# A change to a kernel

A Trainium2 kernel in raw Bass. Each change is traced through the code before it is run; then its result is given, and at the end why.

## The inputs

From the reference program:

~~~python
D_MODEL = 2048
BATCH = 1
SEQ = 256
DEPTH = 2
N_MIXERS = 2
N_ATTN_LAYERS = (DEPTH + N_MIXERS - 1) // N_MIXERS
N_POOL_LAYERS = DEPTH // N_MIXERS
HEAD_DIM = 64
N_HEADS = D_MODEL // HEAD_DIM
N_KV_HEADS = N_HEADS // 8
GQA_GROUP = N_HEADS // N_KV_HEADS
WINDOW = 128
BLOCK = WINDOW
N_BUCKETS = 32
MAX_DISTANCE = 128
POOL_WINDOWS = (2, 4, 8, 16)
N_POOL_GROUPS = len(POOL_WINDOWS)
POOL_GROUP_DIM = D_MODEL // N_POOL_GROUPS
D_FF = 5632
CONV_WIDTH = 3
EPS = 1e-6
NEG_INF = -1e30
kernel_name = "hybrid_swa_sink_pool_convffn"
_drawn_inputs = setup_inputs
def setup_inputs(seed: int = 0) -> dict:
    key = jax.random.key(seed)
    ks = jax.random.split(key, 16)
    f32 = jnp.float32
    qkv_out = (N_HEADS + 2 * N_KV_HEADS) * HEAD_DIM
    return {
        "x": jax.random.normal(ks[0], (BATCH, SEQ, D_MODEL), f32),
        "norm_mix": 1.0 + 0.05 * jax.random.normal(ks[1], (DEPTH, D_MODEL), f32),
        "norm_ffn": 1.0 + 0.05 * jax.random.normal(ks[2], (DEPTH, D_MODEL), f32),
        "rel_bias": 0.5 * jax.random.normal(ks[3], (N_HEADS, N_BUCKETS), f32),
        "attn_w_qkv": jax.random.normal(ks[4], (N_ATTN_LAYERS, D_MODEL, qkv_out), f32) * D_MODEL ** -0.5,
        "attn_q_gain": 1.0 + 0.05 * jax.random.normal(ks[5], (N_ATTN_LAYERS, HEAD_DIM), f32),
        "attn_k_gain": 1.0 + 0.05 * jax.random.normal(ks[6], (N_ATTN_LAYERS, HEAD_DIM), f32),
        "attn_sinks": 0.5 * jax.random.normal(ks[7], (N_ATTN_LAYERS, N_HEADS), f32),
        "attn_w_o": jax.random.normal(ks[8], (N_ATTN_LAYERS, N_HEADS * HEAD_DIM, D_MODEL), f32) * (N_HEADS * HEAD_DIM) ** -0.5,
        "pool_w": jax.random.normal(ks[9], (N_POOL_LAYERS, N_POOL_GROUPS, POOL_GROUP_DIM, POOL_GROUP_DIM), f32) * POOL_GROUP_DIM ** -0.5,
        "pool_scale": 1.0 + 0.05 * jax.random.normal(ks[10], (N_POOL_LAYERS, D_MODEL), f32),
        "ffn_w_up": jax.random.normal(ks[11], (DEPTH, D_MODEL, 2 * D_FF), f32) * D_MODEL ** -0.5,
        "ffn_conv_w": jax.random.normal(ks[12], (DEPTH, CONV_WIDTH, 2 * D_FF), f32) * CONV_WIDTH ** -0.5,
        "ffn_conv_b": 0.02 * jax.random.normal(ks[13], (DEPTH, 2 * D_FF), f32),
        "ffn_w_down": jax.random.normal(ks[14], (DEPTH, D_FF, D_MODEL), f32) * D_FF ** -0.5,
    }
def setup_inputs(seed=0):
    import zlib
    import numpy as np
    out = dict(_drawn_inputs(seed))
    spreads = {}
    factors = {'attn_q_gain': 4.557, 'attn_k_gain': 4.439, 'attn_sinks': 26.7, 'ffn_conv_b': 3.003}
    for name, (base, spread) in spreads.items():
        noise = np.random.default_rng([zlib.crc32(name.encode()), seed]).standard_normal(out[name].shape)
        drawn = base * np.exp(spread * noise) if base else spread * noise
        out[name] = __import__('jax').numpy.asarray(drawn.astype(out[name].dtype))
    for name, factor in factors.items():
        out[name] = (out[name] * factor).astype(out[name].dtype)
    return out
~~~

## The kernel

This version passes the check below. Parts that the changes do not touch are left out, as marked.

~~~python
from contextlib import ExitStack
import concourse.bass as bass
from concourse import mybir
F32 = mybir.dt.float32
F32R = mybir.dt.float32r
I32 = mybir.dt.int32
ALU = mybir.AluOpType
ACT = mybir.ActivationFunctionType
AX = mybir.AxisListType
ds = bass.ds
P = 128
SLOTS = 4
UNIT_K = 4
UNIT_N = 512
POOL_WINDOWS = (2, 4, 8, 16)
# ... lines 16 to 19 left out
BIAS_ROW = 3 * P
def build_trunk(nc, x_in, norm_mix, norm_ffn, rel_bias, w_qkv, q_gain, k_gain, sinks, w_o, w_pool,
                pool_scale, w_up, conv_w, conv_b, w_down, bucket_onehot, inv_count, out):
    T, D = x_in.shape[1], x_in.shape[2]
    DH = q_gain.shape[1]
    NH = sinks.shape[1]
    NB = rel_bias.shape[1]
    NKV = (w_qkv.shape[2] // DH - NH) // 2
    F = w_down.shape[1]
    KC = D // P
    FC = F // P
    TT = T // P
    DG = D // UNIT_N
    FG = F // UNIT_N
    PART = KC // UNIT_K
    WHOLE_PARTS = FG // PART
    LAST_PART = FG - WHOLE_PARTS * PART
    assert (T, TT, DG, NKV, KC, LAST_PART) == (256, 2, 4, 4, 16, 3) and NH == 8 * NKV and NH == NB == 32 and 2 * DH == P
    TURN_KV, TURN_Q0, TURN_WO = 0, 1, 1 + NKV
    TURN_FFN = [TURN_WO + DG, 0]
    PART_TURNS = 2 * PART + DG
    FFN_TURNS = WHOLE_PARTS * PART_TURNS + 2 * LAST_PART + DG * LAST_PART // UNIT_K
    TURN_POOL = TURN_FFN[0] + FFN_TURNS
    TURN_FFN[1] = TURN_POOL + 1
    TURNS = TURN_FFN[1] + FFN_TURNS
    PART_GROUPS = 2 * PART + DG
    FFN_GROUPS = WHOLE_PARTS * PART_GROUPS + 2 * LAST_PART + DG
    GROUP_FFN = [DG, DG + FFN_GROUPS + DG]
    GROUP_POOL = DG + FFN_GROUPS
    ITER_FFN = [0, FG]
# ... lines 50 to 55 stand in the diff
    down_v = [w_down[l].rearrange("(k p) n -> p k n", p=P) for l in range(2)]
    pool_v = [w_pool[0, g].rearrange("(k p) n -> p k n", p=P) for g in range(DG)]
    x_v = x_in[0].rearrange("(t p) d -> p t d", p=P)
    out_v = out[0].rearrange("(t p) d -> p t d", p=P)
    bias_rows_dram = nc.dram_tensor("bias_rows_dram", [NH, BIAS_ROW], F32)
# ... lines 61 to 69 left out
    x_t = place("x_t", [P, KC, T])
    h_hl = place("h_hl", [P, KC, 2 * T], F32R)
    g_at = place_at[0]
    g_hl = place("g_hl", [P, KC, 2 * T], F32R)
    raw = place("raw", [P, SLOTS, UNIT_K, UNIT_N])
    w_hi = place("w_hi", [P, SLOTS, UNIT_K, UNIT_N], F32R)
    w_lo = place("w_lo", [P, SLOTS, UNIT_K, UNIT_N], F32R)
    ident = place("ident", [P, P])
# ... lines 78 to 112 left out
    row_sum = place("row_sum", [P, 2, 4])
    sink_arg = place("sink_arg", [P, 2, 4])
    sink_exp = place("sink_exp", [P, 2, 4])
    row_den = place("row_den", [P, 2, 4])
    row_rinv = place("row_rinv", [P, 2, 4])
# ... lines 118 to 123 stand in the diff
    y_gate = place("y_gate", [P, 4, T])
    y_val = place("y_val", [P, 4, T])
    squares = place("squares", [P, 4, T])
    ssq_part = place("ssq_part", [P, T])
    ssq_local = place("ssq_local", [P, T])
    ssq_all = place("ssq_all", [P, T])
    ssq_mean = place("ssq_mean", [P, 2, T])
    rstd = place("rstd", [P, T])
    taps = place("taps", [P, 2, 4, 2 * FC])
    pool_inv = place("pool_inv", [P, DG, max(POOL_WINDOWS)])
    assert place_at[0] <= nc.sbuf_usable_end
    with ExitStack() as ctx:
        ps = ctx.enter_context(nc.psum_tensor("ps", [P, 8, UNIT_N], F32))
        def sem(name):
            return ctx.enter_context(nc.semaphore(name))
        raw_landed = [sem(f"raw_landed{s}") for s in range(SLOTS)]
        hi_split, lo_split, units_done = sem("hi_split"), sem("lo_split"), sem("units_done")
# ... lines 141 to 149 left out
        h_hi_ready, h_ready = sem("h_hi_ready"), sem("h_ready")
# ... lines 151 to 159 left out
        tail_copied, banks_added = sem("tail_copied"), sem("banks_added")
        x_added = sem("x_added")
        squared, ssq_reduced, ssq_local_ready, ssq_all_ready, token_scale = sem("squared"), sem("ssq_reduced"), sem("ssq_local_ready"), sem("ssq_all_ready"), sem("token_scale")
        pre_scaled, tap_mid, tap_prev, conv_done = sem("pre_scaled"), sem("tap_mid"), sem("tap_prev"), sem("conv_done")
        silu_done, gated, g_hi, g_lo = sem("silu_done"), sem("gated"), sem("g_hi"), sem("g_lo")
        taps_landed = sem("taps_landed")
        pool_inv_landed, pool_chain = sem("pool_inv_landed"), sem("pool_chain")
        out_turned, out_copied = sem("out_turned"), sem("out_copied")
# ... lines 168 to 170 left out
        def _(sp):
            for i in range(4):
                w = D // 4
                sp.dma_start(x_rows[:, :, i * w:(i + 1) * w], x_v[:, :, i * w:(i + 1) * w]).then_inc(x_landed[i], 16)
            def load(turn, slot, src, first=False):
                if not first:
                    sp.wait_ge(lo_split, SLOTS * turn + (slot + 1 - SLOTS))
                sp.dma_start(raw[:, slot], src).then_inc(raw_landed[slot], 16)
# ... lines 179 to 183 left out
            with sp.Fori(0, DG) as j:
                for kq in range(4):
                    load(TURN_WO + j, kq, wo_v[:, 4 * kq:4 * kq + 4, ds(j * UNIT_N, UNIT_N)])
            def load_up(layer, turn, f):
                for half in range(2):
# ... lines 189 to 210 stand in the diff
            for j in range(DG):
                sp.wait_ge(out_copied, j + 1)
                sp.dma_start(out_v[:, :, j * UNIT_N:(j + 1) * UNIT_N],
                             (y_gate if j % 2 == 0 else y_val)[:].rearrange("p a t -> p (a t)").rearrange(
                                 "p (t d) -> p t d", t=TT)).then_inc(out_stored[j % 2], 16)
            for b in range(2):
                sp.wait_ge(out_stored[b], 16 * (DG // 2))
        @block.gpsimd
        def _(pool):
            nc.gpsimd.memset(ident[:], 0.0).then_inc(ident_zero, 1)
            nc.gpsimd.memset(mirror[:], 0.0).then_inc(ident_zero, 1)
            pool.dma_start(gain_rows[0:2 * KC, :], norm_mix.rearrange("l (c p) -> (l c) p", p=P)).then_inc(params_landed, 16)
            pool.dma_start(gain_rows[2 * KC:4 * KC, :], norm_ffn.rearrange("l (c p) -> (l c) p", p=P)).then_inc(params_landed, 16)
            pool.dma_start(gain_rows[4 * KC:5 * KC, :], pool_scale[0].rearrange("(c p) -> c p", p=P)).then_inc(params_landed, 16)
# ... lines 225 to 243 left out
            def load_bias(g, half):
                src = bass.AP(tensor=bias_rows_dram, offset=(g * 8 + 4 * half) * BIAS_ROW,
# ... lines 246 to 255 left out
            pool.wait_ge(biased, 4 * NKV)
            pool.wait_ge(banks_added, 1)
            pool.dma_start(taps[:].rearrange("p l k c -> p (l k c)"), taps_dram.ap()[:, :]).then_inc(taps_landed, 16)
            pool.dma_start(pool_inv[:], inv_count.rearrange("g w -> (g w)").unsqueeze(0).broadcast_to(
                [P, DG * max(POOL_WINDOWS)])).then_inc(pool_inv_landed, 16)
            for n in range(3):
                pool.wait_ge(ssq_local_ready, (DG - 1) * (n + 1))
                if n:
                    pool.wait_ge(token_scale, RSQRT_STEPS * n)
                nc.gpsimd.partition_all_reduce(ssq_all[:], ssq_local[:], P, bass.bass_isa.ReduceOp.add).then_inc(ssq_all_ready, 1)
        @block.scalar
        def _(act):
            def copy_out(j):
                act.wait_ge(out_turned, j + 1)
# ... lines 270 to 276 stand in the diff
                    act.wait_ge(units_done, SLOTS * turn + (slot + 1 - SLOTS))
                nc.scalar.copy(w_hi[:, slot], raw[:, slot]).then_inc(hi_split, 1)
            def write_h_hi(chunks, gain_at):
                for k in chunks:
                    last = nc.scalar.activation(h_hl[:, k, 0:T], x_t[:, k, :], ACT.Identity, scale=gains[:, gain_at + k:gain_at + k + 1])
# ... lines 282 to 315 left out
            def attend(g, turn, last):
# ... lines 317 to 322 left out
                def exps(s):
                    b, lo = s % 2, P * (1 - s % 2)
# ... lines 325 to 330 left out
                def turned_out(s):
                    half, tt = divmod(s, 2)
# ... lines 333 to 364 left out
            def copy_tail(group, end_unit, banks):
                act.wait_ge(units_done, end_unit)
                act.wait_ge(banks_added, group)
                nc.scalar.copy(tail[:], ps[:, banks:banks + 4, T:2 * T]).then_inc(tail_copied, 1)
            def mlp_group(turn, group, it, chunk0):
                for s in range(SLOTS):
                    split_hi(turn + 1, s)
                copy_tail(group, SLOTS * turn + SLOTS, 0)
                split_hi(turn + 2, 0)
                split_hi(turn + 2, 1)
                act.wait_ge(conv_done, 2 * it + 1)
                nc.scalar.activation(y_gate[:], y_gate[:], ACT.Silu).then_inc(silu_done, 1)
                split_hi(turn + 2, 2)
                split_hi(turn + 2, 3)
# ... lines 379 to 407 stand in the diff
                            write_h_hi(range(4 * j, 4 * j + 4), KC)
                if layer == 0:
# ... lines 410 to 422 stand in the diff
            def split_lo(turn, slot):
                dve.wait_ge(hi_split, SLOTS * turn + (slot + 1))
                nc.vector.tensor_tensor(w_lo[:, slot], raw[:, slot], w_hi[:, slot].bitcast(F32), ALU.subtract).then_inc(lo_split, 1)
            def write_h_lo(j, gain_at, n):
                dve.wait_ge(h_hi_ready, n + 1)
                for k in range(4 * j, 4 * j + 4):
                    last = nc.vector.scalar_tensor_tensor(h_hl[:, k, T:2 * T], x_t[:, k, :], gains[:, gain_at + k:gain_at + k + 1],
                                                          h_hl[:, k, 0:T].bitcast(F32), ALU.mult, ALU.subtract)
                last.then_inc(h_ready, 1)
            def mean_rsqrt(total, count, v, r, done, at):
                n = [0]
                def then(ins):
                    n[0] += 1
                    ins.then_inc(done, 1)
# ... lines 437 to 481 left out
            for tt in range(TT):
                rows = q_rows[:, tt, :].rearrange("p (h r d) -> p r h d", h=NKV, r=2)
                for r in range(2):
                    last = nc.vector.scalar_tensor_tensor(
# ... lines 486 to 501 left out
            def attend(g, turn, last):
                nc.vector.tensor_copy(v_group[:], v_rows[:, :, ds(g, 1) if not last else slice(g, g + 1), :]).then_inc(v_group_ready, 1)
                def bias_and_max(s):
                    half, tt = divmod(s, 2)
                    b, lo = s % 2, P * (1 - tt)
# ... lines 507 to 536 left out
                def out_lo(s):
                    half, tt = divmod(s, 2)
                    c0 = 4 * g + 2 * half
                    chunks = ds(c0, 2) if not last else slice(c0, c0 + 2)
# ... lines 541 to 561 left out
            dve.wait_ge(sink_ready, 1)
            with dve.Fori(0, NKV - 1) as g:
                attend(g, TURN_Q0 + 1 + g, False)
            attend(NKV - 1, TURN_WO, True)
            def sum_squares(n):
# ... lines 567 to 572 stand in the diff
                    nc.vector.tensor_tensor(ssq_local[:], ssq_local[:], ssq_part[:], ALU.add).then_inc(ssq_local_ready, 1)
            def token_rsqrt(n):
                dve.wait_ge(ssq_all_ready, n + 1)
                mean_rsqrt(ssq_all[:], D, (ssq_mean[:, 0], ssq_mean[:, 1]), rstd[:], token_scale, n * RSQRT_STEPS)
            for j in range(DG):
                if j:
                    for s in range(SLOTS):
                        split_lo(TURN_WO + j + 1, s)
                dve.wait_ge(units_done, SLOTS * (TURN_WO + j + 1))
                x_group = x_t[:, 4 * j:4 * j + 4, :].rearrange("p c t -> p (c t)")
                nc.vector.tensor_tensor(x_group, x_group, ps[:, 2 * j:2 * j + 2, :].rearrange("p b n -> p (b n)"), ALU.add).then_inc(banks_added, 1)
# ... lines 584 to 596 stand in the diff
                def tap(k, c):
                    return taps[:, layer, k, ds(chunk0 + c, 1)]
                for c in range(4):
                    last = nc.vector.tensor_scalar(y[:, c, :], pre[:, c, :], tap(2, c), tap(3, c), ALU.mult, ALU.add)
                last.then_inc(tap_mid, 1)
                dve.wait_ge(tap_mid, n + 1)
                for c in range(4):
                    last = nc.vector.scalar_tensor_tensor(y[:, c, 1:T], pre[:, c, 0:T - 1], tap(1, c), y[:, c, 1:T], ALU.mult, ALU.add)
                last.then_inc(tap_prev, 1)
                dve.wait_ge(tap_prev, n + 1)
                for c in range(4):
                    last = nc.vector.scalar_tensor_tensor(y[:, c, 2:T], pre[:, c, 0:T - 2], tap(0, c), y[:, c, 2:T], ALU.mult, ALU.add)
                last.then_inc(conv_done, 1)
            def mlp_group(layer, turn, group, it, i, chunk0):
                for s in range(SLOTS):
                    split_lo(turn + 1, s)
                conv(layer, group, 0, 2 * it, y_gate, chunk0)
                for s in range(SLOTS):
                    split_lo(turn + 2, s)
                conv(layer, group + 1, 4, 2 * it + 1, y_val, chunk0 + FC)
                dve.wait_ge(conv_done, 2 * it + 2)
                dve.wait_ge(silu_done, it + 1)
# ... lines 619 to 690 stand in the diff
            pe.wait_ge(params_landed, 16 * 6)
            nc.tensor.transpose(ps[:, 0, 0:5 * KC], gain_rows[0:5 * KC, :], ident[0:5 * KC, 0:5 * KC])
            for l in range(2):
                at = 5 * KC if l == 0 else 0
                for k in range(4):
# ... lines 696 to 700 left out
            nc.tensor.matmul(ps[0:NH, 1, 8 * FC:8 * FC + P], table_p[0:NB, :], onehot[0:NB, :], start=True, stop=True).then_inc(params_turned, 1)
            for i in range(2 * DG):
                pe.wait_ge(x_landed[i // 2], 16)
                if i == 2 * DG - 2:
                    pe.wait_ge(params_ready, 2)
                    pe.wait_ge(bias_built, 1)
                for c in range(2):
                    for tt in range(TT):
                        last = nc.tensor.transpose(ps[:, (2 + i) % 8, c * T + tt * P:c * T + (tt + 1) * P],
                                                   x_rows[:, tt, (2 * i + c) * P:(2 * i + c + 1) * P], ident[:])
                last.then_inc(x_turned, 1)
            def turn_x(j):
# ... lines 713 to 719 stand in the diff
                for k in range(4):
                    c = 4 * kq + k
                    for tt in range(TT):
                        a_hi, a_lo = h_hl[:, c, tt * P:(tt + 1) * P], h_hl[:, c, T + tt * P:T + (tt + 1) * P]
                        o = ps[:, bank0 + tt, :]
                        nc.tensor.matmul(o, a_hi, w_hi[:, kq, k, :], start=(c == 0), stop=False)
# ... lines 726 to 743 stand in the diff
                    for c in range(4):
                        hi, lo = w_hi[:, slot, k, c * P:(c + 1) * P], w_lo[:, slot, k, c * P:(c + 1) * P]
                        both, left = ps[:, banks + c, :], ps[:, banks + c, 0:T]
                        a_both, a_hi = act_hl[:, chunk0 + k, :], act_hl[:, chunk0 + k, 0:T]
                        if ended and k == 3:
                            nc.tensor.matmul(left, lo, a_hi, start=False, stop=False)
                            last = nc.tensor.matmul(both, hi, a_both, start=False, stop=True)
                        else:
                            nc.tensor.matmul(both, hi, a_both, start=(first and k == 0), stop=False)
                            last = nc.tensor.matmul(left, lo, a_hi, start=False, stop=False)
                last.then_inc(units_done, 1)
            for kq in range(4):
                pe.wait_ge(h_ready, kq + 1)
# ... lines 757 to 764 left out
            def attend(g, turn, run_unit, last_group):
# ... lines 766 to 772 left out
                def scores(s):
                    half, tt = divmod(s, 2)
# ... lines 775 to 828 left out
                    run_unit(turn, 3)
            def q_unit(turn, kq):
                if kq == 0:
                    pe.wait_ge(q_ready, 2 * turn - 2 * TURN_Q0)
# ... lines 833 to 879 stand in the diff
def _bucket_onehot(n_buckets, window, max_distance=128):
    import numpy as np
    n = np.arange(window)[::-1]
    exact = n_buckets // 2
# ... lines 884 to 906 left out
~~~

## The check

Each version is built for the chip and then run in the instruction-level simulator with its race detector on. The run must end, and the outputs must be finite and agree with the reference within bounds. A version can fail by a data race, a semaphore race, a deadlock, NaN or inf, wrong values, a read of memory that it has not written, or a refusal by the build. The simulator fills memory that was never written with NaN and refuses most reads of bytes that still belong to an earlier tile.

## Change 1, to the kernel above

~~~diff
--- before.py
+++ after.py
@@ -50,6 +50,12 @@
     X_FFN = [0, (WHOLE_PARTS + 2) * DG]
     X_LAST = [n + WHOLE_PARTS * DG for n in X_FFN]
     X_POOL = (WHOLE_PARTS + 1) * DG
+    OUT_BANKS = [6, 4, 0, 2]
+    PARTS = [PART] * WHOLE_PARTS + [LAST_PART]
+    FIRST_UNITS = [(half, kq) for kq in range(UNIT_K) for half in range(2)]
+    LAST_UNITS = [(j, kq) for kq in range(LAST_PART) for j in range(2)] + [(j, kq) for j in range(2, DG) for kq in range(LAST_PART)]
+    def part_start(layer, part):
+        return TURN_FFN[layer] + part * PART_TURNS, GROUP_FFN[layer] + part * PART_GROUPS, ITER_FFN[layer] + part * PART
     qkv_v = w_qkv[0].rearrange("(k p) n -> p k n", p=P)
     wo_v = w_o[0].rearrange("(k p) n -> p k n", p=P)
     up_v = [w_up[l].rearrange("(k p) n -> p k n", p=P) for l in range(2)]
@@ -118,6 +124,7 @@
     assert place_at[0] <= nc.sbuf_usable_end, (place_at[0], nc.sbuf_usable_end)
     bias_a = nc.alloc_sbuf_tensor_at("bias_a", [P, 4, 2 * P], F32, offset=g_at + (KC - 2) * 2 * T * 4)
     bias_ab = [bias_a, bias_b]
+    z_pool = nc.alloc_sbuf_tensor_at("z_pool", [P, KC, T], F32, offset=g_at)
     place_at[0] = stage_at
     tail = place("tail", [P, 4, T])
     pre = place("pre", [P, 4, T])
@@ -189,22 +196,22 @@
                     for kq in range(4):
                         load(turn + half, kq, up_v[layer][:, 4 * kq:4 * kq + 4, ds(f * UNIT_N + half * F, UNIT_N)])
             for layer in range(2):
-                t0 = TURN_FFN[layer]
-                with sp.Fori(0, WHOLE_PARTS) as part:
-                    with sp.Fori(0, PART) as i:
-                        load_up(layer, t0 + part * PART_TURNS + i * 2, part * PART + i)
-                    with sp.Fori(0, DG) as j:
-                        for kq in range(4):
-                            load(t0 + part * PART_TURNS + (2 * PART + j), kq,
-                                 down_v[layer][:, ds(part * KC + 4 * kq, 4), ds(j * UNIT_N, UNIT_N)])
-                t1 = t0 + WHOLE_PARTS * PART_TURNS
-                with sp.Fori(0, LAST_PART) as i:
-                    load_up(layer, t1 + i * 2, i + WHOLE_PARTS * PART)
-                for n in range(DG * LAST_PART):
-                    j, kq = divmod(n, LAST_PART)
-                    k = WHOLE_PARTS * KC + 4 * kq
-                    load(t1 + 2 * LAST_PART + n // SLOTS, n % SLOTS,
-                         down_v[layer][:, k:k + 4, j * UNIT_N:(j + 1) * UNIT_N])
+                for part, size in enumerate(PARTS):
+                    turn = part_start(layer, part)[0]
+                    if part == 0:
+                        for n, (half, kq) in enumerate(FIRST_UNITS):
+                            load(turn + n // SLOTS, n % SLOTS, up_v[layer][:, 4 * kq:4 * kq + 4, half * F:half * F + UNIT_N])
+                    with sp.Fori(1 if part == 0 else 0, size) as i:
+                        load_up(layer, i * 2 + turn, i + part * PART)
+                    if part < WHOLE_PARTS:
+                        with sp.Fori(0, DG) as j:
+                            for kq in range(4):
+                                load(j + (turn + 2 * PART), kq,
+                                     down_v[layer][:, part * KC + 4 * kq:part * KC + 4 * kq + 4, ds(j * UNIT_N, UNIT_N)])
+                    else:
+                        for n, (j, kq) in enumerate(LAST_UNITS):
+                            k = part * KC + 4 * kq
+                            load(turn + 2 * size + n // SLOTS, n % SLOTS, down_v[layer][:, k:k + 4, j * UNIT_N:(j + 1) * UNIT_N])
                 if layer == 0:
                     for g in range(DG):
                         load(TURN_POOL, g, pool_v[g])
@@ -270,7 +277,7 @@
                 if j >= 2:
                     act.wait_ge(out_stored[j % 2], 16 * (j // 2))
                 nc.scalar.copy((y_gate if j % 2 == 0 else y_val)[:].rearrange("p a t -> p (a t)"),
-                               ps[:, 4 * (j % 2):4 * (j % 2) + 2, :].rearrange("p b n -> p (b n)")).then_inc(out_copied, 1)
+                               ps[:, OUT_BANKS[j]:OUT_BANKS[j] + 2, :].rearrange("p b n -> p (b n)")).then_inc(out_copied, 1)
             def split_hi(turn, slot, first=False):
                 act.wait_ge(raw_landed[slot], 16 * (turn + 1))
                 if not first:
@@ -379,29 +386,44 @@
                 copy_tail(group + 1, SLOTS * turn + 2 * SLOTS, 4)
                 act.wait_ge(gated, it + 1)
                 nc.scalar.copy(g_hl[:, ds(chunk0, 4), 0:T], y_val[:]).then_inc(g_hi, 1)
+            def first_mlp_group(layer, turn, group, it):
+                if layer == 0:
+                    for s in range(SLOTS):
+                        split_hi(turn + 1, s)
+                split_hi(turn + 2, 0)
+                split_hi(turn + 2, 1)
+                copy_tail(group, SLOTS * turn + 2 * SLOTS - 1, 0)
+                split_hi(turn + 2, 2)
+                split_hi(turn + 2, 3)
+                copy_tail(group + 1, SLOTS * turn + 2 * SLOTS, 4)
+                act.wait_ge(conv_done, 2 * it + 1)
+                nc.scalar.activation(y_gate[:], y_gate[:], ACT.Silu).then_inc(silu_done, 1)
+                act.wait_ge(gated, it + 1)
+                nc.scalar.copy(g_hl[:, 0:4, 0:T], y_val[:]).then_inc(g_hi, 1)
             for layer in range(2):
-                t0, g0, it0 = TURN_FFN[layer], GROUP_FFN[layer], ITER_FFN[layer]
-                with act.Fori(0, WHOLE_PARTS) as part:
-                    with act.Fori(0, PART) as i:
-                        mlp_group(part * PART_TURNS + i * 2 + t0, part * PART_GROUPS + i * 2 + g0, part * PART + i + it0, i * 4)
-                    with act.Fori(0, DG // 2) as j2:
-                        for b in range(2):
-                            turn = part * PART_TURNS + j2 * 2 + (t0 + 2 * PART + b)
-                            for s in range(SLOTS):
-                                split_hi(turn + 1, s)
-                            copy_tail(part * PART_GROUPS + j2 * 2 + (g0 + 2 * PART + b), SLOTS * turn + SLOTS, 4 * b)
-                t1, g1 = t0 + WHOLE_PARTS * PART_TURNS, g0 + WHOLE_PARTS * PART_GROUPS
-                with act.Fori(0, LAST_PART) as i:
-                    mlp_group(i * 2 + t1, i * 2 + g1, i + (it0 + WHOLE_PARTS * PART), i * 4)
-                t2, g2 = t1 + 2 * LAST_PART, g1 + 2 * LAST_PART
-                for n in range(DG * LAST_PART):
-                    if t2 + 1 + n // SLOTS < TURNS:
-                        split_hi(t2 + 1 + n // SLOTS, n % SLOTS)
-                    if n % LAST_PART == LAST_PART - 1:
-                        j = n // LAST_PART
-                        if layer == 1 and j:
-                            copy_out(j - 1)
-                        copy_tail(g2 + j, SLOTS * t2 + n + 1, 4 * (j % 2))
+                for part, size in enumerate(PARTS):
+                    turn, group, it = part_start(layer, part)
+                    if part == 0:
+                        first_mlp_group(layer, turn, group, it)
+                    with act.Fori(1 if part == 0 else 0, size) as i:
+                        mlp_group(i * 2 + turn, i * 2 + group, i + it, i * 4)
+                    turn, group = turn + 2 * size, group + 2 * size
+                    if part < WHOLE_PARTS:
+                        with act.Fori(0, DG // 2) as j2:
+                            for b in range(2):
+                                for s in range(SLOTS):
+                                    split_hi(j2 * 2 + (turn + b + 1), s)
+                                copy_tail(j2 * 2 + (group + b), j2 * (2 * SLOTS) + SLOTS * (turn + b + 1), 4 * b)
+                for n, (j, kq) in enumerate(LAST_UNITS):
+                    if turn + 1 + n // SLOTS < TURNS:
+                        split_hi(turn + 1 + n // SLOTS, n % SLOTS)
+                    if kq == LAST_PART - 1:
+                        if layer == 1 and j == 2:
+                            copy_out(0)
+                            copy_out(1)
+                        if layer == 1 and j == 3:
+                            copy_out(2)
+                        copy_tail(group + j, SLOTS * turn + n + 1, 4 * (j % 2))
                         if layer == 0:
                             act.wait_ge(x_added, X_LAST[0] + j + 1)
                             square_x(j, DG + j)
@@ -410,13 +432,20 @@
                     def finish(j):
                         act.wait_ge(x_added, X_POOL + j + 1)
                         write_h_hi(range(4 * j, 4 * j + 4), 3 * KC)
+                    split_hi(TURN_POOL + 1, 0)
+                    split_hi(TURN_POOL + 1, 1)
+                    split_hi(TURN_POOL + 1, 2)
+                    finish(0)
+                    split_hi(TURN_POOL + 1, 3)
+                    finish(1)
+                    finish(2)
+                    split_hi(TURN_POOL + 2, 0)
+                    split_hi(TURN_POOL + 2, 1)
+                    finish(3)
+                    split_hi(TURN_POOL + 2, 2)
+                    split_hi(TURN_POOL + 2, 3)
+                    for j in range(DG):
                         square_x(j, 2 * DG + j)
-                    for j in range(DG):
-                        split_hi(TURN_POOL + 1, j)
-                        copy_tail(GROUP_POOL + j, SLOTS * TURN_POOL + j + 1, 4 * (j % 2))
-                        if j:
-                            finish(j - 1)
-                    finish(DG - 1)
             copy_out(DG - 1)
         @block.vector
         def _(dve):
@@ -567,6 +596,8 @@
                 dve.wait_ge(squared, n + 1)
                 if n % DG == 0 and n:
                     dve.wait_ge(ssq_all_ready, n // DG)
+                if n % DG >= 2:
+                    dve.wait_ge(ssq_local_ready, (DG - 1) * (n // DG) + n % DG - 1)
                 nc.vector.tensor_reduce((ssq_part if n % DG else ssq_local)[:], squares[:].rearrange("p c t -> p t c"), AX.X, ALU.add).then_inc(ssq_reduced, 1)
                 if n % DG:
                     dve.wait_ge(ssq_reduced, n + 1)
@@ -584,13 +615,14 @@
                 dve.wait_ge(banks_added, j + 1)
                 sum_squares(j)
                 write_h_lo(j, 2 * KC, DG + j)
-            token_rsqrt(0)
             dve.wait_ge(taps_landed, 16)
             def add_banks(group, banks):
                 dve.wait_ge(tail_copied, group + (1 - DG))
                 nc.vector.tensor_tensor(pre[:], ps[:, banks:banks + 4, 0:T], tail[:], ALU.add).then_inc(banks_added, 1)
                 dve.wait_ge(banks_added, group + 1)
             def conv(layer, group, banks, n, y, chunk0):
+                if banks:
+                    dve.wait_ge(conv_done, n)
                 add_banks(group, banks)
                 nc.vector.tensor_tensor(pre[:], pre[:], rstd[:].unsqueeze(1).broadcast_to([P, 4, T]), ALU.mult).then_inc(pre_scaled, 1)
                 dve.wait_ge(pre_scaled, n + 1)
@@ -619,72 +651,112 @@
                 nc.vector.tensor_tensor(y_val[:], y_val[:], y_gate[:], ALU.mult).then_inc(gated, 1)
                 dve.wait_ge(g_hi, it + 1)
                 nc.vector.tensor_tensor(g_hl[:, ds(i * 4, 4), T:2 * T], y_val[:], g_hl[:, ds(i * 4, 4), 0:T].bitcast(F32), ALU.subtract).then_inc(g_lo, 1)
+            def gate_values(it, chunks):
+                dve.wait_ge(conv_done, 2 * it + 2)
+                dve.wait_ge(silu_done, it + 1)
+                nc.vector.tensor_tensor(y_val[:], y_val[:], y_gate[:], ALU.mult).then_inc(gated, 1)
+                dve.wait_ge(g_hi, it + 1)
+                nc.vector.tensor_tensor(g_hl[:, chunks, T:2 * T], y_val[:], g_hl[:, chunks, 0:T].bitcast(F32), ALU.subtract).then_inc(g_lo, 1)
+            def mlp_group(layer, turn, group, it, i, chunk0):
+                for s in range(SLOTS):
+                    split_lo(turn + 1, s)
+                conv(layer, group, 0, 2 * it, y_gate, chunk0)
+                for s in range(SLOTS):
+                    split_lo(turn + 2, s)
+                conv(layer, group + 1, 4, 2 * it + 1, y_val, chunk0 + FC)
+                gate_values(it, ds(i * 4, 4))
+            def first_mlp_group(layer, turn, group, it):
+                if layer == 0:
+                    for s in range(SLOTS):
+                        split_lo(turn + 1, s)
+                split_lo(turn + 2, 0)
+                token_rsqrt(2 * layer)
+                split_lo(turn + 2, 1)
+                conv(layer, group, 0, 2 * it, y_gate, 0)
+                split_lo(turn + 2, 2)
+                split_lo(turn + 2, 3)
+                conv(layer, group + 1, 4, 2 * it + 1, y_val, FC)
+                gate_values(it, slice(0, 4))
+            def add_to_x(group, banks, chunks, x_steps):
+                add_banks(group, banks)
+                x_group = x_t[:, chunks, :]
+                nc.vector.tensor_tensor(x_group, x_group, pre[:], ALU.add).then_inc(x_added, 1)
+                dve.wait_ge(x_added, x_steps)
             for layer in range(2):
-                t0, g0, it0 = TURN_FFN[layer], GROUP_FFN[layer], ITER_FFN[layer]
-                with dve.Fori(0, WHOLE_PARTS) as part:
-                    with dve.Fori(0, PART) as i:
-                        mlp_group(layer, part * PART_TURNS + i * 2 + t0, part * PART_GROUPS + i * 2 + g0, part * PART + i + it0, i, part * KC + i * 4)
-                    with dve.Fori(0, DG // 2) as j2:
-                        for b in range(2):
-                            turn = part * PART_TURNS + j2 * 2 + (t0 + 2 * PART + b)
-                            for s in range(SLOTS):
-                                split_lo(turn + 1, s)
-                            add_banks(part * PART_GROUPS + j2 * 2 + (g0 + 2 * PART + b), 4 * b)
-                            x_group = x_t[:, ds(j2 * 8 + 4 * b, 4), :]
-                            nc.vector.tensor_tensor(x_group, x_group, pre[:], ALU.add).then_inc(x_added, 1)
-                            dve.wait_ge(x_added, part * DG + j2 * 2 + (X_FFN[layer] + b + 1))
-                t1, g1 = t0 + WHOLE_PARTS * PART_TURNS, g0 + WHOLE_PARTS * PART_GROUPS
-                with dve.Fori(0, LAST_PART) as i:
-                    mlp_group(layer, i * 2 + t1, i * 2 + g1, i + (it0 + WHOLE_PARTS * PART), i, i * 4 + WHOLE_PARTS * KC)
-                t2, g2 = t1 + 2 * LAST_PART, g1 + 2 * LAST_PART
-                for n in range(DG * LAST_PART):
-                    if t2 + 1 + n // SLOTS < TURNS:
-                        split_lo(t2 + 1 + n // SLOTS, n % SLOTS)
-                    if n % LAST_PART == LAST_PART - 1:
-                        j = n // LAST_PART
-                        add_banks(g2 + j, 4 * (j % 2))
-                        x_group = x_t[:, 4 * j:4 * j + 4, :]
-                        nc.vector.tensor_tensor(x_group, x_group, pre[:], ALU.add).then_inc(x_added, 1)
-                        dve.wait_ge(x_added, X_LAST[layer] + j + 1)
+                for part, size in enumerate(PARTS):
+                    turn, group, it = part_start(layer, part)
+                    if part == 0:
+                        first_mlp_group(layer, turn, group, it)
+                    with dve.Fori(1 if part == 0 else 0, size) as i:
+                        mlp_group(layer, i * 2 + turn, i * 2 + group, i + it, i, i * 4 + part * KC)
+                    turn, group = turn + 2 * size, group + 2 * size
+                    if part < WHOLE_PARTS:
+                        with dve.Fori(0, DG // 2) as j2:
+                            for b in range(2):
+                                for s in range(SLOTS):
+                                    split_lo(j2 * 2 + (turn + b + 1), s)
+                                add_to_x(j2 * 2 + (group + b), 4 * b, ds(j2 * 8 + 4 * b, 4), j2 * 2 + (X_FFN[layer] + part * DG + b + 1))
+                for n, (j, kq) in enumerate(LAST_UNITS):
+                    if turn + 1 + n // SLOTS < TURNS:
+                        split_lo(turn + 1 + n // SLOTS, n % SLOTS)
+                    if kq == LAST_PART - 1:
+                        add_to_x(group + j, 4 * (j % 2), slice(4 * j, 4 * j + 4), X_LAST[layer] + j + 1)
                         if layer == 0:
                             sum_squares(DG + j)
                             write_h_lo(j, KC, 2 * DG + j)
                 if layer == 1:
                     continue
-                token_rsqrt(1)
-                dve.wait_ge(pool_inv_landed, 16)
-                steps = 0
-                for j, window in enumerate(POOL_WINDOWS):
-                    split_lo(TURN_POOL + 1, j)
-                    add_banks(GROUP_POOL + j, 4 * (j % 2))
-                    nc.vector.tensor_tensor(pre[:], pre[:], rstd[:].unsqueeze(1).broadcast_to([P, 4, T]), ALU.mult).then_inc(pool_chain, 1)
-                    steps += 1
-                    dve.wait_ge(pool_chain, steps)
-                    src, dst, spare = pre, y_gate, y_val
+                def scale_z(j):
+                    dve.wait_ge(units_done, SLOTS * TURN_POOL + j + 1)
+                    nc.vector.tensor_tensor(z_pool[:, 4 * j:4 * j + 4, :], ps[:, 2 * j:2 * j + 2, :].rearrange("p b (i t) -> p (b i) t", i=2),
+                                            rstd[:].unsqueeze(1).broadcast_to([P, 4, T]), ALU.mult).then_inc(banks_added, 1)
+                chain_steps = [0]
+                def chained(ins):
+                    ins.then_inc(pool_chain, 1)
+                    chain_steps[0] += 1
+                    dve.wait_ge(pool_chain, chain_steps[0])
+                def pool_group(j):
+                    window, z = POOL_WINDOWS[j], z_pool[:, 4 * j:4 * j + 4, :]
+                    dve.wait_ge(banks_added, GROUP_POOL + j + 1)
+                    src, dst, spare = z, y_gate[:], y_val[:]
                     shift = 1
                     while shift < window:
                         nc.vector.tensor_copy(dst[:, :, 0:shift], src[:, :, 0:shift])
-                        nc.vector.tensor_tensor(dst[:, :, shift:], src[:, :, shift:], src[:, :, 0:T - shift], ALU.add).then_inc(pool_chain, 1)
-                        steps += 1
-                        dve.wait_ge(pool_chain, steps)
+                        chained(nc.vector.tensor_tensor(dst[:, :, shift:], src[:, :, shift:], src[:, :, 0:T - shift], ALU.add))
                         src, dst, spare = dst, spare, dst
                         shift *= 2
-                    nc.vector.tensor_tensor(dst[:, :, 0:window - 1], src[:, :, 0:window - 1],
-                                            pool_inv[:, j, 0:window - 1].unsqueeze(1).broadcast_to([P, 4, window - 1]), ALU.mult)
-                    nc.vector.tensor_scalar(dst[:, :, window - 1:], src[:, :, window - 1:], 1.0 / window, None, ALU.mult).then_inc(pool_chain, 1)
-                    steps += 1
-                    dve.wait_ge(pool_chain, steps)
-                    nc.vector.tensor_tensor(pre[:], dst[:], pre[:], ALU.subtract).then_inc(pool_chain, 1)
-                    steps += 1
-                    dve.wait_ge(pool_chain, steps)
+                    head = slice(0, window - 1)
+                    chained(nc.vector.tensor_tensor(pre[:, :, head], src[:, :, head],
+                                                    pool_inv[:, j, head].unsqueeze(1).broadcast_to([P, 4, window - 1]), ALU.mult))
+                    nc.vector.tensor_tensor(pre[:, :, head], pre[:, :, head], z[:, :, head], ALU.subtract)
+                    chained(nc.vector.scalar_tensor_tensor(pre[:, :, window - 1:], src[:, :, window - 1:], 1.0 / window,
+                                                           z[:, :, window - 1:], ALU.mult, ALU.subtract))
                     for c in range(4):
                         k = 4 * j + c
                         last = nc.vector.scalar_tensor_tensor(x_t[:, k, :], pre[:, c, :], gains[:, 4 * KC + k:4 * KC + k + 1], x_t[:, k, :], ALU.mult, ALU.add)
                     last.then_inc(x_added, 1)
                     dve.wait_ge(x_added, X_POOL + j + 1)
                     write_h_lo(j, 3 * KC, 3 * DG + j)
+                dve.wait_ge(pool_inv_landed, 16)
+                split_lo(TURN_POOL + 1, 0)
+                token_rsqrt(1)
+                scale_z(0)
+                scale_z(1)
+                pool_group(0)
+                split_lo(TURN_POOL + 1, 1)
+                scale_z(2)
+                scale_z(3)
+                split_lo(TURN_POOL + 1, 2)
+                pool_group(1)
+                split_lo(TURN_POOL + 1, 3)
+                pool_group(2)
+                split_lo(TURN_POOL + 2, 0)
+                split_lo(TURN_POOL + 2, 1)
+                pool_group(3)
+                split_lo(TURN_POOL + 2, 2)
+                split_lo(TURN_POOL + 2, 3)
+                for j in range(DG):
                     sum_squares(2 * DG + j)
-                token_rsqrt(2)
         @block.tensor
         def _(pe):
             pe.wait_ge(ident_ready, 2)
@@ -713,7 +785,7 @@
                 pe.wait_ge(x_added, X_LAST[1] + j + 1)
                 for tt in range(TT):
                     for c in range(4):
-                        last = nc.tensor.transpose(ps[:, 4 * (j % 2) + tt, c * P:(c + 1) * P], x_t[:, 4 * j + c, tt * P:(tt + 1) * P], ident[:])
+                        last = nc.tensor.transpose(ps[:, OUT_BANKS[j] + tt, c * P:(c + 1) * P], x_t[:, 4 * j + c, tt * P:(tt + 1) * P], ident[:])
                 last.then_inc(out_turned, 1)
             def rows_unit(turn, kq, bank0):
                 pe.wait_ge(lo_split, SLOTS * turn + (kq + 1))
@@ -726,18 +798,19 @@
                         nc.tensor.matmul(o, a_hi, w_lo[:, kq, k, :], start=False, stop=False)
                         last = nc.tensor.matmul(o, a_lo, w_hi[:, kq, k, :], start=False, stop=(c == KC - 1))
                 last.then_inc(units_done, 1)
-            def narrow_unit(turn, kq, bank0):
-                pe.wait_ge(lo_split, SLOTS * turn + (kq + 1))
+            def narrow_unit(turn, slot, act_hl, chunk0, bank0, first, ended):
+                pe.wait_ge(lo_split, SLOTS * turn + (slot + 1))
                 for k in range(4):
                     for c in range(4):
                         o = ps[:, bank0 + c // 2, (c % 2) * T:(c % 2 + 1) * T]
-                        hi, lo = w_hi[:, kq, k, c * P:(c + 1) * P], w_lo[:, kq, k, c * P:(c + 1) * P]
-                        first = kq == 0 and k == 0 and c % 2 == 0
-                        ended = kq == 3 and k == 3
-                        nc.tensor.matmul(o, hi, g_hl[:, 4 * kq + k, 0:T], start=first, stop=False, skip_group_check=True)
-                        nc.tensor.matmul(o, hi, g_hl[:, 4 * kq + k, T:2 * T], start=False, stop=False, skip_group_check=True)
-                        last = nc.tensor.matmul(o, lo, g_hl[:, 4 * kq + k, 0:T], start=False, stop=ended, skip_group_check=True)
+                        hi, lo = w_hi[:, slot, k, c * P:(c + 1) * P], w_lo[:, slot, k, c * P:(c + 1) * P]
+                        clears = first and k == 0 and c % 2 == 0
+                        nc.tensor.matmul(o, hi, act_hl[:, chunk0 + k, 0:T], start=clears, stop=False, skip_group_check=True)
+                        nc.tensor.matmul(o, hi, act_hl[:, chunk0 + k, T:2 * T], start=False, stop=False, skip_group_check=True)
+                        last = nc.tensor.matmul(o, lo, act_hl[:, chunk0 + k, 0:T], start=False, stop=(ended and k == 3), skip_group_check=True)
                 last.then_inc(units_done, 1)
+            def wo_unit(turn, kq, bank0):
+                narrow_unit(turn, kq, g_hl, 4 * kq, bank0, kq == 0, kq == 3)
             def unit(turn, slot, act_hl, chunk0, banks, first, ended):
                 pe.wait_ge(lo_split, SLOTS * turn + (slot + 1))
                 for k in range(4):
@@ -833,47 +906,55 @@
                 rows_unit(turn, kq, 0)
             with pe.Fori(0, NKV - 1) as g:
                 attend(g, TURN_Q0 + 1 + g, q_unit, False)
-            attend(NKV - 1, TURN_WO, lambda turn, kq: narrow_unit(turn, kq, 0), True)
+            attend(NKV - 1, TURN_WO, lambda turn, kq: wo_unit(turn, kq, 0), True)
             for j in range(1, DG):
                 for kq in range(4):
-                    narrow_unit(TURN_WO + j, kq, 2 * j)
+                    wo_unit(TURN_WO + j, kq, 2 * j)
             def mlp_group(turn, group, h_steps):
                 for half in range(2):
                     pe.wait_ge(banks_added, group + (half - 1))
                     for kq in range(4):
                         pe.wait_ge(h_ready, h_steps + kq + 1)
                         unit(turn + half, kq, h_hl, 4 * kq, 4 * half, kq == 0, kq == 3)
+            def first_mlp_group(turn, group, h_steps):
+                for n, (half, kq) in enumerate(FIRST_UNITS):
+                    if kq == 0:
+                        pe.wait_ge(banks_added, group - 2 + 2 * half)
+                    pe.wait_ge(h_ready, h_steps + kq + 1)
+                    unit(turn + n // SLOTS, n % SLOTS, h_hl, 4 * kq, 4 * half, kq == 0, kq == 3)
             for layer in range(2):
-                t0, g0, it0 = TURN_FFN[layer], GROUP_FFN[layer], ITER_FFN[layer]
                 h_steps = DG if layer == 0 else 3 * DG
-                with pe.Fori(0, WHOLE_PARTS) as part:
-                    with pe.Fori(0, PART) as i:
-                        mlp_group(part * PART_TURNS + i * 2 + t0, part * PART_GROUPS + i * 2 + g0, h_steps)
-                    with pe.Fori(0, DG // 2) as j2:
-                        for b in range(2):
-                            pe.wait_ge(banks_added, part * PART_GROUPS + j2 * 2 + (g0 + 2 * PART + b - 1))
-                            for kq in range(PART):
-                                pe.wait_ge(g_lo, part * PART + (it0 + kq + 1))
-                                unit(part * PART_TURNS + j2 * 2 + (t0 + 2 * PART + b), kq, g_hl, 4 * kq, 4 * b, kq == 0, kq == PART - 1)
-                t1, g1 = t0 + WHOLE_PARTS * PART_TURNS, g0 + WHOLE_PARTS * PART_GROUPS
-                with pe.Fori(0, LAST_PART) as i:
-                    mlp_group(i * 2 + t1, i * 2 + g1, h_steps)
-                t2, g2 = t1 + 2 * LAST_PART, g1 + 2 * LAST_PART
-                for n in range(DG * LAST_PART):
-                    j, kq = divmod(n, LAST_PART)
+                for part, size in enumerate(PARTS):
+                    turn, group, it = part_start(layer, part)
+                    if part == 0:
+                        first_mlp_group(turn, group, h_steps)
+                    with pe.Fori(1 if part == 0 else 0, size) as i:
+                        mlp_group(i * 2 + turn, i * 2 + group, h_steps)
+                    turn, group = turn + 2 * size, group + 2 * size
+                    if part < WHOLE_PARTS:
+                        with pe.Fori(0, DG // 2) as j2:
+                            for b in range(2):
+                                pe.wait_ge(banks_added, j2 * 2 + (group + b - 1))
+                                for kq in range(PART):
+                                    pe.wait_ge(g_lo, it + kq + 1)
+                                    unit(j2 * 2 + (turn + b), kq, g_hl, 4 * kq, 4 * b, kq == 0, kq == PART - 1)
+                for n, (j, kq) in enumerate(LAST_UNITS):
                     if kq == 0:
-                        pe.wait_ge(banks_added, g2 + j - 1)
-                        if layer == 1 and j >= 2:
-                            pe.wait_ge(out_copied, j - 1)
-                    pe.wait_ge(g_lo, it0 + WHOLE_PARTS * PART + kq + 1)
-                    unit(t2 + n // SLOTS, n % SLOTS, g_hl, 4 * kq, 4 * (j % 2), kq == 0, kq == LAST_PART - 1)
-                    if layer == 1 and kq == LAST_PART - 2 and j:
-                        turn_x(j - 1)
+                        pe.wait_ge(banks_added, group + j - 1)
+                        if layer == 1 and j == 3:
+                            pe.wait_ge(out_copied, 2)
+                    pe.wait_ge(g_lo, it + kq + 1)
+                    unit(turn + n // SLOTS, n % SLOTS, g_hl, 4 * kq, 4 * (j % 2), kq == 0, kq == LAST_PART - 1)
+                    if layer == 1 and (j, kq) == (2, 1):
+                        turn_x(0)
+                        turn_x(1)
+                    if layer == 1 and (j, kq) == (3, 1):
+                        turn_x(2)
                 if layer == 0:
                     for j in range(DG):
-                        pe.wait_ge(banks_added, GROUP_POOL + j - 1)
+                        pe.wait_ge(banks_added, GROUP_POOL - 1 + j // 2)
                         pe.wait_ge(h_ready, 2 * DG + j + 1)
-                        unit(TURN_POOL, j, h_hl, 4 * j, 4 * (j % 2), True, True)
+                        narrow_unit(TURN_POOL, j, h_hl, 4 * j, 2 * j, True, True)
             turn_x(DG - 1)
 _INS = ["x", "norm_mix", "norm_ffn", "rel_bias", "attn_w_qkv", "attn_q_gain", "attn_k_gain", "attn_sinks", "attn_w_o",
         "pool_w", "pool_scale", "ffn_w_up", "ffn_conv_w", "ffn_conv_b", "ffn_w_down"]
~~~

### Trace

1. The hunks in diff order.
   - Constants: `OUT_BANKS`, `PARTS`, `FIRST_UNITS`, `LAST_UNITS`, `part_start`.
   - SBUF: `z_pool` [P,16,256] F32 at `g_at`, over `g_hl`.
   - SP loads: first group interleaved by `FIRST_UNITS`, last down units by `LAST_UNITS`; `raw`, `raw_landed`, `lo_split`.
   - `copy_out`: banks from `OUT_BANKS`.
   - ACT FFN: new `first_mlp_group`, Fori from 1 in part 0; `tail_copied`, `silu_done`, `g_hi`.
   - ACT pool: the `copy_tail` calls go; splits of `TURN_POOL + 2` arrive; `square_x` moves to the end.
   - DVE `sum_squares`: a wait on `ssq_local_ready`.
   - DVE: `token_rsqrt(0)` moves into the first group; `conv` waits on `conv_done` for the second half.
   - DVE FFN and pool: `first_mlp_group`, `add_to_x`, `scale_z`, `pool_group`; `banks_added`, `pool_chain`, `z_pool`.
   - PE: `turn_x` banks, `narrow_unit` generalised, `first_mlp_group`, last units reordered, pool units on banks 2j and 2j+1.

2. Constants. KC=16, FC=44, FG=11, DG=4, PART=4, WHOLE_PARTS=2, LAST_PART=3. TURN_FFN[0]=9, FFN_TURNS=24+6+3=33, TURN_POOL=42, TURN_FFN[1]=43, TURNS=76. FFN_GROUPS=24+6+4=34, GROUP_FFN=[4,42], GROUP_POOL=38. `part_start(0,2)` gives turn 33, group 28, iteration 8; these equal the old t1, g1 and `it0 + WHOLE_PARTS * PART`.

3. First group, layer 0 (turn 9, group 4). `FIRST_UNITS` runs (0,0),(1,0),(0,1),(1,1),(0,2),(1,2),(0,3),(1,3). Load, split and unit all use turn+n//4 and slot n%4. Half 0 ends at n=6, so `copy_tail(group, SLOTS * turn + 2 * SLOTS - 1, 0)` waits for unit 7 of the pair, which is right; half 1 ends with unit 8. PE waits `banks_added` >= 2 for banks 0-3 (output-projection groups 0 and 1) and >= 4 for banks 4-7 (groups 2 and 3). Could ACT block PE? `split_hi(turn + 2, 0)` needs only units_done 4*10+1, which is n=4, and `split_hi(turn + 2, 2)` needs n=6; turn 10 was split beforehand. No cycle here.

4. Does the first group's DVE order close? `conv` on group 4 waits `tail_copied` >= 4+1-4 = 1, given by the first `copy_tail`. Then `split_lo` of slots 2 and 3 waits for splits that ACT issues before its second `copy_tail`. That one waits `banks_added` >= 5, given by the first `add_banks`. The silu waits `conv_done` 1 and the gating `conv_done` 2 and `silu_done` 1. It closes. `token_rsqrt(0)` stands before the first read of `rstd`; the body of `mean_rsqrt` is left out.

5. Middle trip: part 1, `i`=1, layer 0. turn=21+2, group=16+2, it=4+1. The arguments match the old formulas, and `Fori(1, size)` in part 0 resumes at turn 11, group 6, iteration 1.

6. Last units, layer 0: turn 39, group 34. Group j=0 ends at n=4, j=1 at n=5, j=2 at n=8, j=3 at n=11. PE waits `banks_added` >= 33, 34, 35, 36 at their first units. Banks 0-3 were last used by group 32 and banks 4-7 by group 33, so j=0 and j=1 have free banks. `split_hi` at n=4 needs units_done of the unit n=4, and that unit needs only splits made at n=0. No cycle.

7. `sum_squares(n)` with n%4 >= 2 waits 3*(n//4)+n%4-1. For n=6 this is 4: three adds for the first sum and one for n=5. The count is exact and met by earlier DVE instructions.

8. Pool bank waits on PE: j=0,1 need `banks_added` >= 37 (group 36, banks 0-3), j=2,3 need >= 38 (group 37, banks 4-7). `narrow_unit` packs two 256-column outputs per bank, with the clear on c=0 and c=2 only. The Trainium skill's PSUM page says the first matmul's clear covers the whole 2 KiB bank, and that later disjoint columns with clear bits overwrite; k=0 of odd c therefore overwrites. Correct.

9. Is `z_pool` over `g_hl` safe? `scale_z(0)` waits units_done 4*42+1. The Trainium skill's TensorE page says matmuls complete in program order, so every layer-0 read of `g_hl` is done. `scale_z` has one PSUM input and `rstd` in SBUF, which is legal on VectorE. `pool_group` reads `z` after `banks_added` >= 38+j+1. Layer 1's next ACT write into `g_hl` comes after `gated`, hence after those DVE reads. Closed.

10. Pool order across engines. `split_hi(43, 0..2)` need pool units 0..2. `finish(0)` needs `pool_group(0)`, which needs only `split_lo(43, 0)` and `scale_z(0)`, `scale_z(1)`. `split_hi(44, 0)` needs layer-1 unit n=0, which has `banks_added` >= 40 and h_ready 13. `split_hi(44, 1)` needs n=1, with `banks_added` >= 42 from `scale_z(3)`. All are met.

11. The removed block took increments with it: does `tail_copied` still add up? The only printed increment is `nc.scalar.copy(tail[:], ps[:, banks:banks + 4, T:2 * T]).then_inc(tail_copied, 1)` in `copy_tail`.
   - Old: 34 in layer 0, 4 in the pool through `copy_tail(GROUP_POOL + j, ...)`, 38 in all. Layer 1's first copy made 39, and the DVE wait for group 42 is 42+(1-4)=39. Exact.
   - New, layer 0: part 0 gives 2+6+4=12, part 1 gives 8+4=12, part 2 gives 6+4=10; 34 in all. The pool gives 0, since the ACT pool hunk has only `split_hi`, `finish` and `square_x`, and `scale_z` raises only `banks_added`.

12. `banks_added`, by contrast, keeps its pool steps: 4+34+4=42. Group numbers therefore still count the pool groups, while `tail_copied` does not. The line `dve.wait_ge(tail_copied, group + (1 - DG))` stands unchanged as context in `add_banks`.

13. Follow layer 1, turn 43, group 42. ACT issues `copy_tail(42, 4*43+7, 0)`: `banks_added` is 42, it passes and `tail_copied` becomes 35. ACT then splits (45,2) and (45,3) and reaches `copy_tail(43, ..., 4)`, which has `act.wait_ge(banks_added, group)` with 43. DVE reaches `conv(layer, 42, 0, ...)`, whose `add_banks` waits `tail_copied` >= 39. Only ACT could raise it, and ACT waits for `banks_added` 43, which only that DVE `add_banks` gives. Could left-out lines supply four more? They are unchanged, and the old count was exact at 39 without them; layer 0's wait of 1 at group 4 agrees. The two engines wait on each other for ever.

14. PE then stops at its next group on `banks_added`, and SP on `lo_split`. The final `turn_x` and `copy_out` changes are never reached: `OUT_BANKS` does not matter to this run.

15. Weighing. Steps 3 to 10 found no earlier race, bad operand or stale read in layer 0 or the pool. The missing four `tail_copied` increments stop DVE at layer 1's first conv on every schedule, with ACT in the other half of the cycle. The forecast is a deadlock there.

Verdict before the run: it deadlocks (chance of passing: 3 in 100).

### Result

The version deadlocked.

~~~text
DeadlockException: Deadlock detected!
simulate(): machine quiescent with 20 timeline(s) still parked — deadlock:
  core 0 I-11895: parked on SemWait { wait: SyncWait { sync_type: semaphore, id: 96, ant_name: Some("barrier_Pool_Activation_PE_DVE_SP_gather"), wait_mode: sem_ge_imm, wait_value: Some(4), wait_reg: None }, receive_overhead_ns: 8 }
  core 0 I-11955: parked on SemWait { wait: SyncWait { sync_type: semaphore, id: 105, ant_name: Some("lo_split"), wait_mode: sem_ge_reg, wait_value: None, wait_reg: Some("SP_tmp_647") }, receive_overhead_ns: 0 }
  core 0 I-1971: parked on SemWait { wait: SyncWait { sync_type: semaphore, id: 162, ant_name: Some("banks_added"), wait_mode: sem_ge_imm, wait_value: Some(43), wait_reg: None }, receive_overhead_ns: 8 }
  core 0 I-4513: parked on SemWait { wait: SyncWait { sync_type: semaphore, id: 161, ant_name: Some("tail_copied"), wait_mode: sem_ge_imm, wait_value: Some(39), wait_reg: None }, receive_overhead_ns: 7 }
[cut]
~~~

## Trying a fix

Step 13: `tail_copied` 39 is DVE's wait for group 42, `banks_added` 43 ACT's; the limit must drop by DG in layer 1, to 35. Separately, `turn_x(0)` writes banks 6-7 before group j=1 is proven read; `banks_added` >= group + 2 supplies that.

~~~diff
--- before.py
+++ after.py
@@ -618,5 +618,5 @@
             dve.wait_ge(taps_landed, 16)
             def add_banks(group, banks):
-                dve.wait_ge(tail_copied, group + (1 - DG))
+                dve.wait_ge(tail_copied, group + (1 - DG * (1 + layer)))
                 nc.vector.tensor_tensor(pre[:], ps[:, banks:banks + 4, 0:T], tail[:], ALU.add).then_inc(banks_added, 1)
                 dve.wait_ge(banks_added, group + 1)
@@ -947,4 +947,5 @@
                     unit(turn + n // SLOTS, n % SLOTS, g_hl, 4 * kq, 4 * (j % 2), kq == 0, kq == LAST_PART - 1)
                     if layer == 1 and (j, kq) == (2, 1):
+                        pe.wait_ge(banks_added, group + 2)
                         turn_x(0)
                         turn_x(1)
~~~

Layer 0 still waits for 1 at group 4; layer 1 now waits for 35 at group 42, exactly what the first copy gives, and the offset holds to the end. The added PE wait needs group j=1, whose units and splits precede it, so it should close no cycle. `layer` is read from the enclosing loop, as every caller runs inside it. What remains is a race hidden behind the deadlock in code never yet run. Chance of passing: 84 in 100.

The patched version passed the check.

The patched version passed, not run on a chip. That confirms the new `tail_copied` limit, which cures the deadlock and leaves the waited step a matching copy. It does not prove the wait on `banks_added`: no run tested that hunk alone or showed its race. What it gives up is `turn_x(0)` overlapping the reading of group j=1. Putting that group's `x_added` step into `turn_x` for j=0 would order it too.

## Why change 1 failed

The rule comes from the code: a wait must be reachable by its increments, and a limit written in group numbers must subtract every earlier group that does not raise that semaphore. The old offset `1 - DG` subtracts the four output-projection groups, and after the change the four pool groups must be subtracted as well. Before the change the four pool copies in ACT kept the formula exact. A chip would hang too (not run): the Trainium skill's page on hangs names unsatisfiable semaphore waits as a usual cause.

The trace in hindsight. The forecast was right. Steps 11 to 13 decided it, and they hold.

Step 10 is false in "needs only `split_lo(43, 0)` and `scale_z(0)`, `scale_z(1)`": DVE also passes `dve.wait_ge(pool_inv_landed, 16)` and `token_rsqrt(1)` before `pool_group(0)`. Step 6 slips likewise in "needs only splits made at n=0": that unit also waits for `g_lo` at it+3. So does step 3 in "needs only units_done 4*10+1": `split_hi` first waits for `raw_landed[slot]`, and that load waits for `lo_split` of the slot's previous turn. The verdict rests on none of the three.

Step 4 left `mean_rsqrt` open as left out; that DVE parks at 39, after `token_rsqrt(2)`, settles that it does not block.

Step 14 set `OUT_BANKS` aside untested. As printed there, `turn_x(0)` writes banks 6 and 7 after waiting on `x_added` for group j=0 alone, while group j=1 may still have unread sums in banks 4-7. The patched version orders the two; whether the check would have refused the code without that wait was not run.

To carry over. When a change removes some increments of one semaphore but keeps those of another that shares its numbering, recount each wait written in that number after the removed block.
